# A change to a kernel

A Trainium2 kernel in Tile. Each change is traced through the code before it is run; then its result is given, and at the end why.

## The inputs

From the reference program:

~~~python
D_MODEL = 1024
BATCH = 1
SEQ = 512
DEPTH = 1
CHUNK = 64
Q_BLOCK = 128
SB_HEADS = 8
SB_HEAD_DIM = 64
SB_WIDTH = SB_HEADS * SB_HEAD_DIM
SSM_WIDTH = D_MODEL // 2
SSM_GROUP = 16
SSM_GROUPS = SSM_WIDTH // SSM_GROUP
SSM_STATE = 64
DT_MIN = 1e-3
DT_MAX = 1e-1
FFN_HIDDEN = ((8 * D_MODEL // 3 + 255) // 256) * 256
IN_SPLITS = (SB_WIDTH, 2 * SB_WIDTH, 3 * SB_WIDTH, 3 * SB_WIDTH + SSM_WIDTH,
             3 * SB_WIDTH + SSM_WIDTH + D_MODEL)
IN_COLS = 3 * SB_WIDTH + SSM_WIDTH + 2 * D_MODEL
N_MOD = 6
DEEPNORM_ALPHA = (2 * DEPTH) ** 0.25
DEEPNORM_BETA = (8 * DEPTH) ** -0.25
LN_EPS = 1e-5
kernel_name = "hybrid_sb_s5_deepnorm_adaln"
_first_inputs = setup_inputs
_narrow_inputs = setup_inputs
~~~

The reference program's inputs, by name, type and shape:

~~~text
x: float32 [1, 512, 1024]
c: float32 [1, 1024]
w_ada: float32 [1, 1024, 6144]
b_ada: float32 [1, 6144]
w_in: float32 [1, 1024, 4096]
w_sb_up: float32 [1, 512, 1024]
ssm_a_re: float32 [1, 32, 64]
ssm_a_im: float32 [1, 32, 64]
ssm_log_dt: float32 [1, 32]
ssm_b_re: float32 [1, 32, 64, 16]
ssm_b_im: float32 [1, 32, 64, 16]
ssm_c_re: float32 [1, 32, 16, 64]
ssm_c_im: float32 [1, 32, 16, 64]
ssm_d: float32 [1, 512]
w_glu: float32 [1, 512, 512]
b_glu: float32 [1, 512]
w_ssm_up: float32 [1, 512, 1024]
w_out: float32 [1, 1024, 1024]
ln1_g: float32 [1, 1024]
ln1_b: float32 [1, 1024]
w_ffn_in: float32 [1, 1024, 5632]
w_ffn_out: float32 [1, 2816, 1024]
ln2_g: float32 [1, 1024]
ln2_b: float32 [1, 1024]
~~~

## The kernel

This version passes the check below. Parts that the changes do not touch are left out, as marked.

~~~python
import math
from collections import deque
from contextlib import ExitStack, contextmanager
import numpy as np
import concourse.bacc as bacc
import concourse.bass as bass
import concourse.tile as tile
from concourse import mybir
from concourse.bass_utils import run_bass_kernel_spmd
from concourse.masks import make_identity
F32 = mybir.dt.float32
F32R = mybir.dt.float32r
I32 = mybir.dt.int32
AF = mybir.ActivationFunctionType
ALU = mybir.AluOpType
P = 128
S = 512
D = 1024
KC = D // P
NT = S // P
T = 4
NQ = 16
FH = 2816
NF = FH // P
ALPHA = 2.0 ** 0.25
EPS = 1e-5
BIG = 1e30
MAGIC = 1.5 * 2.0 ** 23
def _parts(x, bits):
    out = []
    for b in bits:
        m = 2.0 ** (b - 1 - math.floor(math.log2(abs(x))))
        out.append(math.floor(x * m) / m)
        x -= out[-1]
    return out + [float(np.float32(x))]
C1, C2, C3 = _parts(2 * math.pi, (8, 10))
C23 = float(np.float32(2 * math.pi - C1))
LN2A, LN2B = _parts(math.log(2.0), (14,))
NS = 53
NRAW = 8
NHI = 4
LATER = {**{("gate", i): 1 for i in range(9, 16)}, **{("up", i): 1 for i in range(4)}, ("out", 0): 1}
GPRE = 8
KEEP = 4
CUT = 3
PL = 5
TAIL = 256
ENG, FENG = "VGVVVGVGGGGVVGGG", "GGGV"
XE, BE, ME, HE = "VVVV", "VVVV", "VVAVAAAV", "VVVVVVVV"
LAST = 6
FIRST = 2
ND = (NF - FIRST) // 2
class Slots:
    def __init__(self, things):
        self.free = deque(things)
    def get(self):
        return self.free.popleft()
    def put(self, *things):
        self.free.extend(things)
def _build(tc, I, out):
    nc = tc.nc
    V, G = nc.vector, nc.gpsimd
    tt, ts, stt = V.tensor_tensor, V.tensor_scalar, V.scalar_tensor_tensor
    act, acopy = nc.scalar.activation, nc.scalar.copy
    cnt = [0]
    def nm(s):
        cnt[0] += 1
        return f"{s}_{cnt[0]}"
    names = ["first", "feed", "ssm", "qkv", "later", "attn", "gates", "mix", "ffn"]
    streams = {n: 100000 * (i + 1) for i, n in enumerate(names)}
    @contextmanager
    def prio(name):
        old = tc.cur_priority
        tc.cur_priority = streams[name]
        yield
        streams[name] = tc.cur_priority
        tc.cur_priority = old
    sig, lns = [], []
    @contextmanager
    def after(instrs):
        with ExitStack() as st:
            for i in instrs:
                st.enter_context(tc.issue_after(i.ins))
            yield
    def exp_table(instrs):
        with after(instrs):
            return nc.scalar.preload_act_table_set("natural_log_exp_and_others")
    const = tc.alloc_tile_pool(name="const", bufs=1)
    wp = tc.alloc_tile_pool(name="wp", bufs=2)
    psp = tc.alloc_tile_pool(name="psp", bufs=1, space=bass.MemoryType.PSUM)
    def ct(shape, s, dt=F32):
        return const.tile(shape, dt, tag=s, name=s)
    hbuf = [ct([P, KC, S], f"h{i}", F32R) for i in range(2)]
    hpairs = [[h[:, k, :] for h in hbuf] for k in range(KC)]
    places = deque(range(NS))
    tiles = {}
    def get(dt=F32):
        i = places.popleft()
        ap = const.tile([P, 512], dt, tag=f"s{i}", name=nm(f"s{i}"))
        tiles[id(ap)] = (i, ap)
        return ap
    def put(*aps):
        for ap in aps:
            places.append(tiles.pop(id(ap))[0])
    banks = [psp.tile([P, 512], F32, tag=f"b{i}", name=f"b{i}") for i in range(8)]
    def load(o, i):
        return tc.keep_in_program_order(nc.sync.dma_start(out=o, in_=i))
    def mm(o, lhsT, rhs, start, stop, **kw):
        return nc.tensor.matmul(o, lhsT, rhs, start=start, stop=stop, skip_group_check=True, **kw)
    def mm3(o, a, b, start, stop):
        r = mm(o, a[0], b[0], start, False)
        mm(o, a[0], b[1], False, False)
        mm(o, a[1], b[0], False, stop)
        return r
    def sub(dst, a, b, eng=V):
        return eng.tensor_tensor(dst, a, b, ALU.subtract)
    def split(x, n=512, eng=V, keep=False):
        h, l = get(F32R), get(F32R)
        acopy(h[:, :n], x[:, :n])
        sub(l[:, :n], x[:, :n], h[:, :n], eng)
        if not keep:
            put(x)
        return h, l
    def unit(view, a, b, eng=V):
        with prio("feed"):
            raw = wp.tile([P, D], F32, tag="raw", name=nm("raw"), bufs=NRAW)
            load(raw.rearrange("p (a b) -> p a b", a=a), view)
            hi = wp.tile([P, D], F32R, tag="whi", name=nm("whi"), bufs=NHI)
            lo = wp.tile([P, D], F32R, tag="wlo", name=nm("wlo"), bufs=NHI)
            acopy(hi, raw)
            if eng is None:
                act(lo, raw, AF.Copy, scale=-1.0)
                G.dma_start(out=lo, in_=raw, accum_op=ALU.add)
            else:
                sub(lo, raw, hi, eng)
        return hi.rearrange("p (a b) -> p a b", a=a), lo.rearrange("p (a b) -> p a b", a=a)
    def slot_unit(view, a, b, eng=V):
        raw = wp.tile([P, D], F32, tag="raw", name=nm("raw"), bufs=NRAW)
        load(raw.rearrange("p (a b) -> p a b", a=a), view)
        return [split(raw[:, h * 512:(h + 1) * 512], 512, eng, keep=True) for h in range(2)]
    def bc(ap, shape, axes):
        for a in axes:
            ap = ap.unsqueeze(a)
        return ap.to_broadcast(shape)
    rows128 = lambda ap: ap.rearrange("(k p) n -> p k n", p=P)
    w_in, w_glu, w_up, w_sb = rows128(I["w_in"]), rows128(I["w_glu"]), rows128(I["w_ssm_up"]), rows128(I["w_sb_up"])
    w_o, w_f, w_d, w_ada = rows128(I["w_out"]), rows128(I["w_ffn_in"]), rows128(I["w_ffn_out"]), rows128(I["w_ada"])
    cv = ct([P, KC], "cv")
    bfm = ct([P, 48], "bfm")
    xs = [[get(), get()] for _ in range(NT)]
    spar_, sbc_ = get(), [get(), get()]
    spar = spar_[:, 0:64]
    with prio("first"):
        for i in range(NT):
            for j in range(2):
                load(xs[i][j], I["x"][i * P:(i + 1) * P, j * 512:(j + 1) * 512])
            if i == 1:
                load(cv, I["c_t"])
                load(bfm, I["b_ada_t"])
                load(spar, I["ssm_s"])
    nc.scalar.preload_act_table_set("natural_log_exp_and_others")
    ident = ct([P, P], "ident")
    make_identity(nc, ident)
    ones = ct([P, P], "ones")
    G.memset(ones, 1.0)
    cst = ct([P, 5], "cst")
    V.memset(cst[:, 0:1], 1.0)
    V.memset(cst[:, 1:2], EPS)
    V.memset(cst[:, 2:3], math.pi / 2)
    V.memset(cst[:, 3:4], -math.pi / 2)
    V.memset(cst[:, 4:5], 0.0)
    one_c, eps_c, hpi_c, nhpi_c, zero_c = (cst[:, i:i + 1] for i in range(5))
    ca = ct([P, KC], "ca")
    caz = ct([P, KC, 32], "caz")
    V.memset(caz, 0.0)
    act(ca, cv, AF.Exp, scale=-1.0)
    V.tensor_scalar_add(ca, ca, 1.0)
    V.reciprocal(ca, ca)
    V.tensor_mul(ca, ca, cv)
    V.tensor_copy(caz[:, :, 0:1], ca.unsqueeze(2))
    for j in (1, 4):
        V.tensor_scalar_add(bfm[:, j * 8:j * 8 + 8], bfm[:, j * 8:j * 8 + 8], 1.0)
    bview = bfm.rearrange("p (j k) -> p j k", j=6)
    def ada_acc(dst, src, n, init=None):
        m = D // n
        for k in range(KC):
            if k % m == 0:
                raw = wp.tile([P, D], F32, tag="raw", name=nm("ra"), bufs=NRAW).rearrange("p (k n) -> p k n", k=m)
                load(raw, src[:, k:k + m, :])
            r_ = raw[:, k % m, :]
            if k == 0 and init is None:
                ts(dst, r_, ca[:, 0:1], None, ALU.mult)
            else:
                stt(dst, r_, ca[:, k:k + 1], init if k == 0 else dst, ALU.mult, ALU.add)
    def ada_gate(j, i, dst):
        col = j * D + i * 256
        G.memset(dst, 0.0)
        load(dst[0:1, :], I["b_ada"][0:1, col:col + 256])
        ada_acc(dst, w_ada[:, :, col:col + 256], 256, dst)
    def ada_gate_pe(j, i, dst):
        col = j * D + i * 256
        G.memset(dst, 0.0)
        load(dst[0:1, :], I["b_ada"][0:1, col:col + 256])
        o = bk.get()
        for k0 in (0, 4):
            raw = wp.tile([P, D], F32, tag="raw", name=nm("ra"), bufs=NRAW).rearrange("p (k n) -> p k n", k=4)
            load(raw, w_ada[:, k0:k0 + 4, col:col + 256])
            for g in range(4):
                mm(o[32 * g:32 * g + 32, 0:256], caz[:, k0 + g, :], raw[:, g, :], k0 == 0, k0 == 4, tile_position=(0, 32 * g))
        tt(dst, o[:, 0:256], dst, ALU.add)
        bk.put(o)
    def bcast(name):
        g = []
        for i in range(2):
            x_ = get()
            load(x_, I[name][0:1, i * 512:(i + 1) * 512].partition_broadcast(P))
            g.append(x_)
        return g
    def norm_stats(halves, pre=()):
        st = wp.tile([P, 4, 6], F32, tag="st", name=nm("st"), bufs=4)
        mv = wp.tile([P, 4], F32, tag="mv", name=nm("mv"), bufs=8)
        for i, x in enumerate(halves):
            V.bn_stats(st[:, i, :], x)
        V.bn_aggr(mv[:, 0:2], st[:, 0:len(halves)].rearrange("p a b -> p (a b)"))
        with after(pre):
            act(mv[:, 2:3], mv[:, 1:2], AF.Ln, bias=eps_c)
            lns.append(act(mv[:, 2:3], mv[:, 2:3], AF.Exp, scale=-0.5))
        stt(mv[:, 3:4], mv[:, 0:1], -1.0, mv[:, 2:3], ALU.mult, ALU.mult)
        return mv[:, 0:1], mv[:, 2:3], mv[:, 3:4]
    def cols(slot, widths):
        o, r = 0, []
        for w in widths:
            r.append(slot[:, o:o + w])
            o += w
        assert o <= 512
        return r
    with prio("first"):
        stats = [norm_stats(x) for x in xs]
        for j in range(2):
            for i in range(NT):
                mu, rstd, nmr = stats[i]
                if j:
                    act(xs[i][j], xs[i][j], AF.Identity, bias=nmr, scale=rstd)
                else:
                    ts(xs[i][j], xs[i][j], mu, rstd, ALU.subtract, ALU.mult)
        pu, pq = banks[0:4], banks[4:6]
        hT = hpairs
    mods = {}
    ws_ = {}
    def prep(kc):
        with prio("first"):
            if kc < 2 or kc % 2 == 0:
                n = 1 if kc < 2 else 2
                raws = {}
                kk = KC // n
                for m in range(2):
                    for k in range(0, KC, kk):
                        raw = wp.tile([P, D], F32, tag=("whi", "wlo")[m], name=nm("wa"), bufs=NHI)
                        raws[k, m] = raw.rearrange("p (k n) -> p k n", n=n * P)
                for k in range(0, KC, step := kk // 2 if n == 1 else kk):
                    for m in range(2):
                        k1 = k - k % kk
                        load(raws[k1, m][:, k - k1:k - k1 + step], w_ada[:, k:k + step, m * D + kc * P:m * D + (kc + n) * P])
                pa = banks[6]
                nk = KC * n // 2
                for k in range(nk):
                    for g in range(4):
                        k_ = k if n == 2 else (g % 2) * nk + k
                        r = k_ % kk
                        mm(pa[32 * g:32 * g + 32, 0:P], caz[:, k_, :], raws[k_ - r, g // 2][:, r, g % n * P:g % n * P + P],
                           k == 0, k == nk - 1, tile_position=(0, 32 * g))
                ac = get()
# ... lines 273 to 292 left out
            for i in range(NT):
                nc.tensor.transpose(tp[:, i * P:(i + 1) * P], xs[i][kc // 4][:, (kc % 4) * P:(kc % 4 + 1) * P], ident)
            h = hT[kc]
            hf = get()
# ... lines 297 to 302 left out
            if kc % 4 == 3:
                put(*[x[kc // 4] for x in xs])
            ws_[kc] = wu_, wq_
    def ramp(kc):
        if kc + 1 < KC:
            prep(kc + 1)
        with prio("first"):
            (wu_, wq_), h = ws_.pop(kc), hT[kc]
            f, l = kc == 0, kc == KC - 1
            for m in range(T):
                tok = [a.rearrange("p (j l) -> p l j", l=T)[:, m, :] for a in h]
                mm3(pu[m], tok, wu_, f, l)
            for m in range(2):
                mm3(pq[m], [a[:, m * P:(m + 1) * P] for a in wq_], h, f, l)
            put(*wu_, *wq_)
# ... lines 318 to 320 left out
    def rounded(e, n, x, by, less=0.0):
        e.tensor_scalar(n, x, by, less, ALU.mult, ALU.subtract)
        e.tensor_scalar(n, n, MAGIC, MAGIC, ALU.add, ALU.subtract)
    def reduce_angle(e, p_, n, parts, less=0.125):
        rounded(e, n, p_, 1.0 / (2 * math.pi), less)
        for c in parts:
            e.scalar_tensor_tensor(p_, n, -c, p_, ALU.mult, ALU.add)
# ... lines 328 to 341 left out
    def sincos(sn, cs, a):
        for o, b in ((sn, nhpi_c), (cs, zero_c)):
            act(o, a, AF.Abs, bias=b)
            sins.append(act(o, o, AF.Sin, scale=-1.0, bias=hpi_c))
# ... lines 346 to 426 left out
    def fbank():
        fcnt[0] += 1
        return banks[6 + fcnt[0] % 2]
    def fm_one(view, h, K=KC, o=None, eng=V):
        w = unit(view, K, P, eng) if K == KC else view
        o = fbank() if o is None else o
        for kc in range(K):
            mm3(o, [x[:, kc, :] for x in w], h[kc], kc == 0, kc == K - 1)
        return o
    qT, kT, vT = ([get() for _ in range(4)] for _ in range(3))
    gm_acc, sf_acc = [], []
    gpre = [get() for _ in range(GPRE)]
    gs, gb = [], []
    def evac_q(p_, i, dst, scale):
        with prio("feed"):
            act(dst[i], p_, AF.Copy, scale=scale)
    U = [get() for _ in range(4)]
    with prio("first"):
        for l in range(T):
            for s in range(4):
                src = pu[l][:, s * P:(s + 1) * P].rearrange("p (q c) -> p q c", q=4)
                dst = U[s].rearrange("p (q l c) -> p q l c", q=4, l=T)[:, :, l, :]
                acopy(dst, src) if s % 2 else V.tensor_copy(dst, src)
    for m in range(2):
        evac_q(pq[m], m, qT, 0.125)
    bk = Slots(banks[0:6])
    sA, sB = slice(0, 64), slice(64, 128)
    def cmul_part(dst, x, y, z, w, op, nl, eng=V):
        a_, b_ = get(), get()
        a, b = (x_[:, :64 * nl].rearrange("p (q l c) -> p q l c", q=4, l=nl) for x_ in (a_, b_))
        eng.tensor_tensor(a, x, y, ALU.mult)
        eng.tensor_tensor(b, z, w, ALU.mult)
        eng.tensor_tensor(dst[sA][..., 0, :], a[sA], b[sA], op)
        eng.tensor_tensor(dst[sB][..., 1, :], a[sB], b[sB], op)
        put(a_, b_)
    def ssm_slice(s):
        q4 = slice(4 * s, 4 * s + 4)
        sn, cs = tabs[s]
        shb = [P, 4, T, 16]
        bl_ = [get(), get()]
        bl = [x.rearrange("p (q l g c) -> p q l g c", q=4, l=T, g=2) for x in bl_]
        for x in bl_:
            G.memset(x, 0.0)
        wr_, wi_ = bc(wbr[:, q4], shb, [3]), bc(wbi[:, q4], shb, [3])
        br_, bi_ = bc(b_re[:, q4], shb, [2]), bc(b_im[:, q4], shb, [2])
        cmul_part(bl[0], wr_, br_, wi_, bi_, ALU.subtract, T)
        cmul_part(bl[1], wr_, bi_, wi_, br_, ALU.add, T)
        LT = []
        for i in range(2):
            pt = bk.get()
            for q in range(4):
                nc.tensor.transpose(pt[:, q * P:(q + 1) * P], bl[i][:, q].rearrange("p l g c -> p (l g c)"), ident)
            LT.append(get())
            acopy(LT[i], pt)
            bk.put(pt)
        pt = bk.get()
        for q in range(4):
            nc.tensor.transpose(pt[:, q * P:(q + 1) * P], U[s][:, q * P:(q + 1) * P], ident)
        UT = get()
        acopy(UT, pt)
        bk.put(pt)
        put(U[s])
        shc = [P, 4, 5, 16]
        ce = []
        for i in range(2):
            x_ = wp.tile([P, D], F32, tag="raw", name=nm("ce"), bufs=NRAW)[:, 0:640]
            G.memset(x_, 0.0)
            ce.append(x_.rearrange("p (q l g c) -> p q l g c", q=4, l=5, g=2))
        l5 = [bc(x[:, q4, 0:5], shc, [3]) for x in (lre, lim, nre, nim)]
        cr_, ci_ = bc(c_re[:, q4], shc, [2]), bc(c_im[:, q4], shc, [2])
        cmul_part(ce[0], l5[0], cr_, l5[1], ci_, ALU.subtract, 5, G)
        cmul_part(ce[1], l5[3], cr_, l5[2], ci_, ALU.add, 5, G)
        pd = bk.get()
        bb = [get(), get()]
        for i in range(2):
            acopy(bb[i].rearrange("p (q l c) -> p q l c", q=4, l=T),
                  bc(bl[i][:, :, T - 1].rearrange("p q g c -> p q (g c)"), [P, 4, T, 32], [2]))
        put(*bl_)
        for q in range(4):
            for i in range(2):
                mm(pd[:, q * P:(q + 1) * P], bb[i][:, q * P:(q + 1) * P],
                   ce[i][:, q, 0:T].rearrange("p l g c -> p (l g c)"), i == 0 and q == 0, i == 1)
        put(*bb)
        Dm = get()
        G.memset(Dm, 0.0)
        D3 = as4(Dm)
        for l in range(T):
            rows = slice(32 * l, 32 * l + 32)
            acopy(D3[rows, :, 32 * l:P], as4(pd)[rows, :, 0:P - 32 * l])
        bk.put(pd)
        for q in range(4):
            stt(D3[:, q, :], ident, dsk[:, 4 * s + q:4 * s + q + 1], D3[:, q, :], ALU.mult, ALU.add)
        Sre, Sim = bk.get(), bk.get()
        for q in range(4):
            qs = slice(q * P, (q + 1) * P)
            mm(Sre[:, qs], LT[0][:, qs], UT[:, qs], q == 0, True)
            mm(Sim[:, qs], LT[1][:, qs], UT[:, qs], q == 0, True)
        put(*LT)
        rt = get()
        acopy(as4(rt), bc(mg[:, q4, 4], [P, 4, P], [2]))
        V.memset(as4(rt)[:, :, 0:1], 0.0)
        b1, b2, b3, b4 = (get() for _ in range(4))
        g1, g2, g3, g4 = b1, b2, b3, b4
        tt(g1, Sre, cs, ALU.mult)
        tt(g2, Sim, sn, ALU.mult)
        tt(g1, g1, g2, ALU.add)
        tt(g3, Sim, cs, ALU.mult)
        tt(g4, Sre, sn, ALU.mult)
        tt(g3, g3, g4, ALU.subtract)
        bk.put(Sre, Sim)
        V.tensor_tensor_scan(g2, rt, g1, 0.0, ALU.mult, ALU.add)
        V.tensor_tensor_scan(g4, rt, g3, 0.0, ALU.mult, ALU.add)
        xr, xi = get(), get()
        V.memset(as4(xr)[:, :, 0:1], 0.0)
        V.memset(as4(xi)[:, :, 0:1], 0.0)
        tt(g1, g2, cs, ALU.mult)
        tt(g3, g4, sn, ALU.mult)
# ... lines 544 to 548 left out
        py = bk.get()
        for q in range(4):
            qs = slice(q * P, (q + 1) * P)
            mm(py[:, qs], xr[:, qs], ce[0][:, q, 1:5].rearrange("p l g c -> p (l g c)"), q == 0, False)
            mm(py[:, qs], xi[:, qs], ce[1][:, q, 1:5].rearrange("p l g c -> p (l g c)"), False, False)
            mm(py[:, qs], UT[:, qs], Dm[:, qs], False, True)
        put(xr, xi, UT, Dm)
        y_ = get()
        acopy(y_.rearrange("p (l q c) -> p l q c", l=T, q=4), py.rearrange("p (q l c) -> p l q c", q=4, l=T))
        bk.put(py)
        return y_
    def qk_tile(i):
        o = fm_one(w_in[:, :, 256 + P * i:256 + P + P * i], hT, eng=None)
        if i < 2:
            evac_q(o, 2 + i, qT, 0.125)
        else:
            evac_q(o, i - 2, kT, 1.0)
    def v_tiles(i):
        us = [unit(w_in[:, k:k + 4, 1024 + 256 * i:1280 + 256 * i], 4, 256, None) for k in (0, 4)]
        for m2 in range(2):
            o = fbank()
            for m in range(2):
                tk = slice((2 * m2 + m) * P, (2 * m2 + m + 1) * P)
                for kc in range(KC):
                    mm3(o[:, m * 256:(m + 1) * 256], [a[:, tk] for a in hT[kc]],
                        [x[:, kc % 4, :] for x in us[kc // 4]], kc == 0 and m == 0, kc == KC - 1)
            with prio("feed"):
                for h in range(2):
                    acopy(vT[2 * i + h].rearrange("p (k c) -> p k c", k=NT)[:, 2 * m2:2 * m2 + 2, :],
                          o.rearrange("p (m c) -> p m c", m=2)[:, :, h * P:(h + 1) * P])
    def gate_w(i):
        col = (3072, 2048)[i // 8] + P * (i % 8)
        return w_in[:, :, col:col + P]
    glu_w = [w_glu[:, :, 128 * m:128 * m + 256] for m in (0, 2)]
    up_w = [[w[:, :, 256 * i:256 * i + 256] for w in (w_up, w_sb)] for i in range(4)]
    def gate_tile(i, eng):
        lst = (gs, gb)[i // 8]
        o = fm_one(gate_w(i), hT, eng=eng)
        with prio("feed"):
            g = gpre.pop(0) if gpre else get()
            acopy(g, o)
        lst.append(g)
    with prio("ssm"):
        ys = []
    dense = [lambda i=i: qk_tile(i) for i in range(6)] + [lambda i=i: v_tiles(i) for i in range(2)]
    for s in range(4):
        with prio("ssm"):
            ys.append(ssm_slice(s))
        with prio("qkv"):
            for f in dense[2 * s:2 * s + 2]:
                f()
    put(spar_, *sbc_, *spp)
    HALVES = [(0, [(384, [(0, 0, 256), (1, 256, 128)])]),
              (256, [(512, [(0, 0, 256), (1, 256, 256)]), (384, [(2, 0, 256), (3, 256, 128)])])]
    HEAD = slice(0, 64), slice(64, 128)
    attnT = []
    last_exp = []
    def half_head(a, q_, k_, kl, vs, at, q0, layout, Z):
        rows = HEAD[a]
        q2_, k2_ = q_[a], k_[a]
        first = lambda kb: max(q0, kb * P)
        loc = {kb: (i, o, w) for i, (n, bl) in enumerate(layout) for kb, o, w in bl}
        kbs = sorted(loc)
        for kb in kbs:
            i, o, w = loc[kb]
            ks, qs = slice(kb * P, kb * P + P), slice(first(kb), q0 + 256)
            oz = Z[i][:, o:o + w]
            mm(oz, k2_[:, ks], q2_[:, qs], o == 0, False)
            mm(oz, kl[a][:, ks], q2_[:, qs], False, False)
        twice = lambda x: x.unsqueeze(1).to_broadcast([P, 2, x.shape[-1]])
        blocks = [z.rearrange("p (b c) -> p b c", c=256) for z in Z]
        mm(blocks[-1][:, :, 0:P], bigI, twice(negtri), False, False)
        L = []
        for i, (n, bl) in enumerate(layout):
            e = get()
            ef = e[:, :n]
            ts(ef, Z[i][:, :n], 40.0, None, ALU.min)
            act(ef, ef, AF.Exp)
            act(ef, ef, AF.Ln, bias=one_c)
            tt(ef, Z[i][:, :n], ef, ALU.max)
            L.append(split(e, n))
        for i, (n, bl) in enumerate(layout):
            for l in L[i]:
                mm(Z[i][:, :n], negtri, l[:, :n], False, False)
        for p_ in range(2):
            last = L[-1][p_]
            if len(Z) > 1:
                mm(Z[0][:, 0:256], negones, L[0][p_][:, 256:512], False, False)
                mm(blocks[0], negones, twice(last[:, 0:256]), False, False)
                mm(blocks[0][:, :, P:256], negones, twice(last[:, 256:384]), False, p_ == 1)
            mm(Z[-1][:, P:256], negones, last[:, 256:384], False, p_ == 1)
        for l in L:
            put(*l)
        W = []
        for i, (n, bl) in enumerate(layout):
            e = get()
            last_exp.append(act(e[:, :n], Z[i][:, :n], AF.Exp))
            W.append(split(e, n, G))
        pa = Z[0][:, 0:256]
        for kb in kbs:
            i, o, w = loc[kb]
            vt = vs[a][:, kb * P:(kb + 1) * P]
            for p_ in range(2):
                mm(pa[:, first(kb) - q0:], vt, W[i][p_][:, o:o + w], kb == 0 and p_ == 0, kb == kbs[-1] and p_ == 1)
# ... lines 653 to 658 left out
    def later(at):
        with prio("later"):
            for _ in range(LATER.get(at, 0)):
                i = len(pieces)
                pieces.append(at)
                if i % 2 == 0:
                    (gm_acc if i < 4 else sf_acc).append(get())
                if i < 4:
                    ada_gate(2, i, gm_acc[i // 2][:, i % 2 * 256:i % 2 * 256 + 256])
                    continue
                j = i - 4
                ada_acc(sf_acc[j // 2][:, j % 2 * 256:j % 2 * 256 + 256], w_ada[:, :, 3 * D + j * 256:3 * D + j * 256 + 256], 256)
# ... lines 671 to 706 left out
    with prio("mix"):
        for y_ in ys:
# ... lines 709 to 711 left out
            for l in range(T):
                nc.tensor.transpose(pt[:, l * P:(l + 1) * P], y_[:, l * P:(l + 1) * P], ident)
            x_ = get()
            acopy(x_.rearrange("p (j l) -> p l j", l=T), pt.rearrange("p (l j) -> p l j", l=T))
            bk.put(pt)
            put(y_)
            yT.append(x_)
    def sigmoid(o, i, **kw):
        with after(gelus + crit):
            sig.append(act(o, i, AF.Sigmoid, **kw))
# ... lines 722 to 799 left out
        def ln1_block(i):
            tk = slice(i * P, (i + 1) * P)
            z = []
            for h in range(2):
                p_ = po[i][h]
                z_ = get()
                tt(z_, p_, gmx[h], ALU.mult)
                bk.put(p_)
                if h:
                    (V, G)[XE[i] == "G"].tensor_tensor(z_, xr[i][h], z_, ALU.add)
                else:
                    stt(z_, xr[i][h], ALPHA, z_, ALU.mult, ALU.add)
                put(xr[i][h])
                z.append(z_)
            mu, rstd, nmr = norm_stats(z, [pre])
            act(z[1], z[1], AF.Identity, bias=nmr, scale=rstd)
            tt(z[1], z[1], l1g[1], ALU.mult)
            (V, G)[BE[i] == "G"].tensor_tensor(z[1], z[1], l1b[1], ALU.add)
            stt(z[0], z[0], mu, l1g[0], ALU.subtract, ALU.mult)
            stt(z[0], z[0], rstd, l1b[0], ALU.mult, ALU.add)
            x1.append(z)
            mu, rstd, nmr = norm_stats(z, [pre])
            for h in range(2):
                n1 = get()
                if h:
                    act(n1, z[h], AF.Identity, bias=nmr, scale=rstd)
                else:
                    ts(n1, z[h], rstd, nmr, ALU.mult, ALU.add)
                tp = bk.get()
                for k in range(4):
                    nc.tensor.transpose(tp[:, k * P:(k + 1) * P], n1[:, k * P:(k + 1) * P], ident)
                for k in range(4):
                    kc = 4 * h + k
                    ks = slice(k * P, (k + 1) * P)
                    if ME[2 * i + h] == "V":
                        ts(n1[:, ks], tp[:, ks], sfx[:, 1, kc:kc + 1], sfx[:, 0, kc:kc + 1], ALU.mult, ALU.add)
                    else:
                        act(n1[:, ks], tp[:, ks], AF.Identity, bias=sfx[:, 0, kc:kc + 1], scale=sfx[:, 1, kc:kc + 1])
                bk.put(tp)
                src = n1.rearrange("p (k n) -> p k n", k=4)
                hi, lo = (x[:, 4 * h:4 * h + 4, tk] for x in hbuf)
                acopy(hi, src)
                sub(lo, src, hi, (V, G)[HE[2 * i + h] == "G"])
                hf[h, i] = n1
        proj([0, 1])
        ps = bk.get()
        for j in range(16):
            mm(ps[:, j:j + 1], sf_acc[j // 4][:, j % 4 * P:j % 4 * P + P], ones[:, 0:1], j == 0, True)
        sfx = ct([P, 2, KC], "sfx")
        tt(sfx, ps[:, 0:16].rearrange("p (j k) -> p j k", j=2), bview[:, 3:5, :], ALU.add)
        bk.put(ps)
        put(*sf_acc)
        proj([2, 3])
        for x in mg2:
            put(*x)
        for k in range(KEEP):
            for x in wo[k]:
                put(*x)
        for i in range(NT):
            with prio("first"):
                ln1_block(i)
        put(*l1g, *l1b)
    with prio("ffn"):
        first, wx = [], []
        for i in range(FIRST):
            for c in (0, FH):
                view = w_f[:, :, c + P * i:c + P * i + P]
                if len(first) < 2:
                    w = unit(view, KC, P, (V, G)[FENG[len(first)] == "G"])
                    w = [[x[:, k, :] for x in w] for k in range(KC)]
                else:
                    pair = slot_unit(view, KC, P, (V, G)[FENG[len(first)] == "G"])
                    wx += pair
                    w = [[x[:, k % 4 * P:k % 4 * P + P] for x in pair[k // 4]] for k in range(KC)]
                first.append(w)
        part = [get() for _ in range(FIRST)]
        def first_half(n0):
            ts_ = slice(n0, n0 + 256)
            for i in range(FIRST):
                o = bk.get()
                for c in range(2):
                    for kc in range(KC):
                        mm3(o[:, 256 * c:256 * c + 256], first[2 * i + c][kc], [x[:, ts_] for x in h2[kc]],
                            kc == 0 and c == 0, kc == KC - 1)
                g = part[i][:, ts_]
                with after(lns[-1:]):
                    act(g, o[:, 0:256], AF.Silu)
                tt(g, o[:, 256:512], g, ALU.mult)
                bk.put(o)
        half = lambda k0, n0: [[x[:, n0:n0 + 256] for x in h2[k]] for k in range(k0, k0 + 4)]
        def piece(dp, c, k0):
            with prio("feed"):
                raw = wp.tile([P, D], F32, tag="raw", name=nm("raw"), bufs=NRAW)
                col = c + P * (FIRST + 2 * dp)
                load(raw.rearrange("p (a b) -> p a b", a=4), w_f[:, k0:k0 + 4, col:col + 256])
            return raw
        def plus(x, y):
            with prio("feed"):
                r = wp.tile([P, D], F32, tag="raw", name=nm("raw"), bufs=NRAW)
                tt(r, x, y, ALU.add)
            return r
        def operand(x):
            with prio("feed"):
                hi = wp.tile([P, D], F32R, tag="whi", name=nm("whi"), bufs=NHI)
                lo = wp.tile([P, D], F32R, tag="wlo", name=nm("wlo"), bufs=NHI)
                acopy(hi, x)
                sub(lo, x, hi)
            return hi, lo
        def product(o, x, h, first):
            w = operand(x)
            for q in range(2):
                for k in range(4):
                    cs = slice(k * 256 + q * P, k * 256 + q * P + P)
                    mm3(o[:, q * 256:q * 256 + 256], [x_[:, cs] for x_ in w], h[k], first and q == 0 and k == 0, k == 3)
        def split_h(fs, scale=1.0):
            r = []
            for kp in range(2):
                h, l = get(F32R), get(F32R)
                held.extend((h, l))
                for j, f in enumerate(fs):
                    src = f.rearrange("p (k n) -> p k n", k=4)[:, 2 * kp:2 * kp + 2]
                    h_, l_ = (x.rearrange("p (k n) -> p k n", k=2)[:, :, j * P:(j + 1) * P] for x in (h, l))
                    act(h_, src, AF.Copy, scale=scale)
                    stt(l_, src, scale, h_, ALU.mult, ALU.subtract)
                r += [[x[:, k * 256:k * 256 + 256] for x in (h, l)] for k in range(2)]
            return r
        held = []
        def combine():
            hN, hM, hB, hD = [], [], [], []
            for j in range(2):
                n, m, t, u = (get() for _ in range(4))
                sub(n, hf[0, j], hf[0, j + 2])
                tt(m, hf[1, j + 2], n, ALU.add)
                sub(t, hf[1, j + 2], hf[0, j + 2])
                sub(u, m, hf[1, j])
                put(*(hf[h, i] for h in range(2) for i in (j, j + 2)))
                for l, x_ in zip((hN, hM, hB, hD), (n, m, t, u)):
                    l.append(x_)
            r = split_h(hN), split_h(hM, -1.0), split_h(hB), split_h(hD)
            put(*hN, *hM, *hB, *hD)
            return r
        dps = [{} for _ in range(ND)]
        silus = []
        def silu(x):
            with after(lns[-1:]):
                silus.append(act(x, x, AF.Silu))
        def p_x1(dp):
            d = dps[dp]
            d["a"], d["c"] = piece(dp, 0, 0), None
            d["X"], d["c1"] = bk.get(), get()
            product(d["X"], d["a"], half(0, 0), True)
            acopy(d["c1"], d["X"])
        def p_b(dp):
            d = dps[dp]
            d["b"] = piece(dp, 0, 4)
            o = bk.get()
            product(o, d["b"], half(4, 0), True)
            tt(d["c1"], o, d["c1"], ALU.add)
            bk.put(o)
            silu(d["c1"])
        first_half(0)
        for dp in range(2):
            p_x1(dp)
        for dp in range(2):
            p_b(dp)
        first_half(256)
        hN, hM, hB, hD = combine()
        for x in wx:
            put(*x)
        acts, spent = [], []
        gfx = gmx
        for g in part:
            h_ = split(g)
            acts.append(lambda m, h_=h_: [x[:, m * P:(m + 1) * P] for x in h_])
            spent.append(list(h_))
        for dp in range(ND):
            d, nxt = dps[dp], 2 <= dp + 1 < ND
            c_, d_ = piece(dp, FH, 0), piece(dp, FH, 4)
            s1 = plus(c_, d_)
            s2 = plus(s1, d["a"])
            product(d["X"], s2, hM, False)
            v = get()
            acopy(v, d["X"])
            y = bk.get()
            product(y, s1, hN, True)
            product(d["X"], plus(d["a"], c_), hB, False)
            w = get()
            acopy(w, d["X"])
            tt(w, y, w, ALU.add)
            if nxt:
                p_x1(dp + 1)
            product(d["X"], d_, hD, False)
            stt(d["c1"], d["X"], -1.0, d["c1"], ALU.mult, ALU.mult)
            bk.put(d["X"])
            if nxt:
                p_b(dp + 1)
            product(y, plus(s2, d["b"]), half(4, 256), False)
            tt(v, y, v, ALU.add)
            bk.put(y)
            silu(v)
            stt(v, w, -1.0, v, ALU.mult, ALU.mult)
            put(w)
            d["f"] = d["c1"], v
            if 2 <= dp < 6:
                j = dp - 2
                ada_gate_pe(5, j, gfx[j // 2][:, j % 2 * 256:j % 2 * 256 + 256])
            if dp == 6:
                for j in range(2):
                    p_ = bk.get()
                    mm(p_, ones, gfx[j], True, True)
                    act(gfx[j], p_, AF.Identity, bias=one_c)
                    bk.put(p_)
        put(*held)
        def parts(dp):
            h_ = [split(f) for f in dps[dp]["f"]]
            for q in range(2):
                acts.append(lambda m, q=q: [x[:, q * 256 + m % 2 * P:q * 256 + m % 2 * P + P] for x in h_[m // 2]])
            spent.extend([[], [x for y in h_ for x in y]])
        with after(silus[-1:]):
            for m in range(NT):
                for h in range(2):
                    act(x1[m][h], x1[m][h], AF.Copy, scale=ALPHA)
        pf = [[bk.get(), bk.get()] for i in range(NT)]
        for kc in range(NF - LAST):
            if kc == len(acts):
                parts((kc - FIRST) // 2)
            w = unit(w_d[:, kc:kc + 1, :], 1, D)
            for m in range(NT):
                for h in range(2):
                    mm3(pf[m][h], acts[kc](m),
                        [x[:, 0, h * 512:(h + 1) * 512] for x in w], kc == 0, False)
            put(*spent[kc])
        l2g, l2b = bcast("ln2_g"), bcast("ln2_b")
        order, ws = [], {}
        for kc in range(NF - LAST, NF):
            if kc == len(acts):
                parts((kc - FIRST) // 2)
            view = w_d[:, kc:kc + 1, :]
            if kc < NF - NHI:
                ws[kc] = slot_unit(view, 1, D)
                order.append(kc)
            else:
                w = unit(view, 1, D)
                ws[kc] = [[x[:, 0, h * 512:(h + 1) * 512] for x in w] for h in range(2)]
                order.insert(kc - NF + NHI if kc < NF - 1 else LAST, kc)
        pre = exp_table(silus[-1:])
        zl, tail = get(), slice(512 - TAIL, 512)
        tt(zl[:, tail], pf[NT - 1][1][:, tail], gfx[1][:, tail], ALU.mult)
        tt(zl[:, tail], zl[:, tail], x1[NT - 1][1][:, tail], ALU.add)
        for m in range(NT):
            end = m == NT - 1
            z = [get(), zl if end else get()]
            pieces = [(0, 0, 512)] + ([(1, 0, 512 - TAIL), (1, 512 - TAIL, TAIL)] if end else [(1, 0, 512)])
            for h, c0, n in pieces:
                p_ = (pf[0][0] if c0 else pf[m][h])[:, c0:c0 + n]
                for kc in order:
                    mm3(p_, acts[kc](m),
                        [x[:, c0:c0 + n] for x in ws[kc][h]], c0 > 0 and kc == order[0], kc == order[-1])
            for h, c0, n in pieces:
                z_, p_ = z[h][:, c0:c0 + n], (pf[0][0] if c0 else pf[m][h])[:, c0:c0 + n]
                if c0:
                    tt(p_, p_, gfx[h][:, c0:c0 + n], ALU.mult)
                    tt(z_, p_, z_, ALU.add)
                else:
                    tt(z_, p_, gfx[h][:, c0:c0 + n], ALU.mult)
                    tt(z_, z_, x1[m][h][:, c0:c0 + n], ALU.add)
            mu, rstd, nmr = norm_stats([z[h][:, c0:c0 + n] for h, c0, n in pieces], [pre])
            if not end:
                for h in range(2):
                    act(z[h], z[h], AF.Identity, bias=nmr, scale=rstd)
                    tt(z[h], z[h], l2g[h], ALU.mult)
                    G.tensor_tensor(z[h], z[h], l2b[h], ALU.add)
                    load(out[m * P:(m + 1) * P, h * 512:(h + 1) * 512], z[h])
            else:
# ... lines 1074 to 1083 left out
    psp.release()
    wp.release()
    const.release()
def _arrays(inputs):
# ... lines 1088 to 1092 left out
    dsk = np.tile(g["ssm_d"][0].reshape(NQ, 32).T, (T, 1))
    bc = [pairs(g["ssm_b_re"][0]), pairs(g["ssm_b_im"][0]),
          pairs(g["ssm_c_re"][0].transpose(0, 2, 1)), pairs(g["ssm_c_im"][0].transpose(0, 2, 1))]
    return {
        "x": c(g["x"][0]),
        "c_t": c(g["c"][0].reshape(KC, P).T),
# ... lines 1099 to 1116 left out
def kernel(**inputs):
    arrays = _arrays(inputs)
    nc = bacc.Bacc("TRN2", target_bir_lowering=False, num_devices=1)
    I = {n: nc.dram_tensor(n, a.shape, mybir.dt.from_np(a.dtype), kind="ExternalInput").ap() for n, a in arrays.items()}
    out = nc.dram_tensor("out", (S, D), F32, kind="ExternalOutput").ap()
    with tile.TileContext(nc, schedule_with_timeline_sim=True) as tc:
        _build(tc, I, out)
    r = run_bass_kernel_spmd(nc, [arrays], core_ids=[0])
    return r.results[0]["out"].reshape(1, S, D)
~~~

## The check

Each version is built for the chip and then run in the instruction-level simulator with its race detector on. The run must end, and the outputs must be finite and agree with the reference within bounds. A version can fail by a data race, a semaphore race, a deadlock, NaN or inf, wrong values, a read of memory that it has not written, or a refusal by the build. The simulator fills memory that was never written with NaN and refuses most reads of bytes that still belong to an earlier tile. Tile gives a tile its slot at its first write; tiles of one tag take their slots in the order in which the code first writes them, while other ready work may be reordered; a deadlock over slots is found when the kernel is built. The race detector takes semaphore waits and drains, with what follows from them, as order. Queue order serves between TensorE's matmuls and transposes, except in the row-tile case below; on another engine it does not order a compute instruction's write after an earlier compute instruction's read, whatever the distance. It also counts as data races, when nothing orders them, two engines on one PSUM bank and 32-partition quadrant, reads included; two matmuls from different row tiles of one tiling mode into one bank and quadrant; and two Pool instructions in which different Q7 cores both read or both write the same 16 partitions, the cores being counted from each operand's start partition. A wait on an engine's compute instruction covers its earlier compute instructions. Most reads of SBUF or PSUM bytes last written under another tensor's name are refused, padding included.

## Change 1, to the kernel above

~~~diff
--- before.py
+++ after.py
@@ -103,6 +103,11 @@
         for ap in aps:
             places.append(tiles.pop(id(ap))[0])
     banks = [psp.tile([P, 512], F32, tag=f"b{i}", name=f"b{i}") for i in range(8)]
+    pieces_of = {"w": deque(range(4)), "ra": deque([4, 5]), "ce": deque([6, 7])}
+    def piece_of(kind, name):
+        i = pieces_of[kind][0]
+        pieces_of[kind].rotate(-1)
+        return wp.tile([P, D], F32, tag=f"raw{i}", name=nm(name), bufs=1)
     def load(o, i):
         return tc.keep_in_program_order(nc.sync.dma_start(out=o, in_=i))
     def mm(o, lhsT, rhs, start, stop, **kw):
@@ -123,7 +128,7 @@
         return h, l
     def unit(view, a, b, eng=V):
         with prio("feed"):
-            raw = wp.tile([P, D], F32, tag="raw", name=nm("raw"), bufs=NRAW)
+            raw = piece_of("w", "raw")
             load(raw.rearrange("p (a b) -> p a b", a=a), view)
             hi = wp.tile([P, D], F32R, tag="whi", name=nm("whi"), bufs=NHI)
             lo = wp.tile([P, D], F32R, tag="wlo", name=nm("wlo"), bufs=NHI)
@@ -135,7 +140,7 @@
                 sub(lo, raw, hi, eng)
         return hi.rearrange("p (a b) -> p a b", a=a), lo.rearrange("p (a b) -> p a b", a=a)
     def slot_unit(view, a, b, eng=V):
-        raw = wp.tile([P, D], F32, tag="raw", name=nm("raw"), bufs=NRAW)
+        raw = piece_of("w", "raw")
         load(raw.rearrange("p (a b) -> p a b", a=a), view)
         return [split(raw[:, h * 512:(h + 1) * 512], 512, eng, keep=True) for h in range(2)]
     def bc(ap, shape, axes):
@@ -185,7 +190,7 @@
         m = D // n
         for k in range(KC):
             if k % m == 0:
-                raw = wp.tile([P, D], F32, tag="raw", name=nm("ra"), bufs=NRAW).rearrange("p (k n) -> p k n", k=m)
+                raw = piece_of("ra", "ra").rearrange("p (k n) -> p k n", k=m)
                 load(raw, src[:, k:k + m, :])
             r_ = raw[:, k % m, :]
             if k == 0 and init is None:
@@ -203,7 +208,7 @@
         load(dst[0:1, :], I["b_ada"][0:1, col:col + 256])
         o = bk.get()
         for k0 in (0, 4):
-            raw = wp.tile([P, D], F32, tag="raw", name=nm("ra"), bufs=NRAW).rearrange("p (k n) -> p k n", k=4)
+            raw = piece_of("ra", "ra").rearrange("p (k n) -> p k n", k=4)
             load(raw, w_ada[:, k0:k0 + 4, col:col + 256])
             for g in range(4):
                 mm(o[32 * g:32 * g + 32, 0:256], caz[:, k0 + g, :], raw[:, g, :], k0 == 0, k0 == 4, tile_position=(0, 32 * g))
@@ -489,7 +494,7 @@
         shc = [P, 4, 5, 16]
         ce = []
         for i in range(2):
-            x_ = wp.tile([P, D], F32, tag="raw", name=nm("ce"), bufs=NRAW)[:, 0:640]
+            x_ = piece_of("ce", "ce")[:, 0:640]
             G.memset(x_, 0.0)
             ce.append(x_.rearrange("p (q l g c) -> p q l g c", q=4, l=5, g=2))
         l5 = [bc(x[:, q4, 0:5], shc, [3]) for x in (lre, lim, nre, nim)]
@@ -598,6 +603,7 @@
             for f in dense[2 * s:2 * s + 2]:
                 f()
     put(spar_, *sbc_, *spp)
+    pieces_of["w"].extend([6, 7])
     HALVES = [(0, [(384, [(0, 0, 256), (1, 256, 128)])]),
               (256, [(512, [(0, 0, 256), (1, 256, 256)]), (384, [(2, 0, 256), (3, 256, 128)])])]
     HEAD = slice(0, 64), slice(64, 128)
@@ -859,6 +865,7 @@
             with prio("first"):
                 ln1_block(i)
         put(*l1g, *l1b)
+    pieces_of["w"] = pieces_of["ra"] = deque(range(NRAW))
     with prio("ffn"):
         first, wx = [], []
         for i in range(FIRST):
@@ -889,13 +896,13 @@
         half = lambda k0, n0: [[x[:, n0:n0 + 256] for x in h2[k]] for k in range(k0, k0 + 4)]
         def piece(dp, c, k0):
             with prio("feed"):
-                raw = wp.tile([P, D], F32, tag="raw", name=nm("raw"), bufs=NRAW)
+                raw = piece_of("w", "raw")
                 col = c + P * (FIRST + 2 * dp)
                 load(raw.rearrange("p (a b) -> p a b", a=4), w_f[:, k0:k0 + 4, col:col + 256])
             return raw
         def plus(x, y):
             with prio("feed"):
-                r = wp.tile([P, D], F32, tag="raw", name=nm("raw"), bufs=NRAW)
+                r = piece_of("w", "raw")
                 tt(r, x, y, ALU.add)
             return r
         def operand(x):
~~~

### Trace

1. The diff, in order.
- After `banks`: `pieces_of` holds three deques, "w" = 0..3, "ra" = 4, 5, "ce" = 6, 7. `piece_of` takes the head index, rotates, and returns a [P, D] F32 tile of tag `raw{i}` with `bufs=1`.
- `unit` and `slot_unit`: raw tile from kind "w".
- `ada_acc` and `ada_gate_pe`: raw tile from "ra".
- `ssm_slice`: each `ce` from "ce".
- After `put(spar_, *sbc_, *spp)`: "w" gains 6 and 7.
- After `put(*l1g, *l1b)`: "w" and "ra" become one shared `deque(range(NRAW))`, 0..7.
- `piece` and `plus`: raw tile from "w".
- No bank, shape, engine or semaphore line changes.

2. Space and operands. Before, tag "raw" had 8 slots of 1024 × 4 = 4096 bytes per partition. After, eight tags have one slot of 4096 bytes each. The sum is 32 KiB both times, so there is no growth. The operands keep shape, dtype, engine and memory. This closes.

3. What does change is the choice of slot. With one tag of eight slots, a new tile could take whichever slot was free. With `bufs=1` per tag, a new tile must take the one slot of its index, and must wait until the previous tile of that index has had all its accessors. `rotate(-1)` walks the indices in strict turn, whether or not the tile there is still in use.

4. "ce" in `ssm_slice`. Slice 0 takes 6 and 7, slice 1 takes 6 and 7 again. Can slice 1 wait on something that comes later than itself? The printed readers of slice 0's `ce` are the `cmul_part` calls, the `pd` matmuls and the `py` matmuls, all written before slice 1's `G.memset(x_, 0.0)`. Nothing printed in slice 0 needs a `ce` of slice 1. Part of `ssm_slice` is left out, but `ce` is a local list there. The wait points backward, so the slices only lose overlap. Each `ce` is cleared by that memset under its new name before reading. This closes.

5. "ra" before the reset. `ada_acc` with n = 256 has m = 4, so it allocates at k = 0 and k = 4, tags 4 and 5. The last reader of the first tile is the `stt` at k = 3, which depends only on `dst` and `ca`. The next `ada_acc` finds 4 and 5 behind it in code order. The priority streams may reorder work, but a wait on earlier accessors that need no later raw tile does not cycle. No cycle is visible in the printed lines.

6. "w" before the reset. `unit` holds its raw tile only from `load` to `acopy` and the subtract (or the Copy plus accumulating DMA). `v_tiles` makes two units, qk tiles one each. A tile waits on the unit four allocations earlier, whose readers need only `whi`/`wlo` slots, and those have NHI = 4 as before. After the four SSM slices the deque has just moved on by some number of turns. Appending 6 and 7 gives six indices in some order, and their earlier `ce` owners end with the `py` matmuls. Users in left-out lines (`proj`, the attention section) cannot be counted, but the reset below makes their count irrelevant afterwards.

7. The FFN section after the reset. The deque is fresh, so the order is 0, 1, ..., 7. Allocations in the order of the code:
- FIRST = 2 with `c in (0, FH)` gives four weights. `len(first) < 2` sends two to `unit`: tags raw0, raw1. The other two go to `slot_unit`: raw2, raw3.
- `first_half(0)` allocates no raw tile; it uses banks and `part`.
- `p_x1(0)`: `d["a"]` = raw4. `p_x1(1)`: `d["a"]` = raw5.
- `p_b(0)`: `d["b"]` = raw6. `p_b(1)`: `d["b"]` = raw7.
- `first_half(256)` uses banks and `part`, and `combine` and the `split` of `part` use `get()`, so no raw tile. `product` calls `operand`, which uses whi and wlo only.

All eight tags are used once, and the deque's head is 0 again.

8. Loop trip dp = 0, with ND = (22 − 2) // 2 = 10.
- `c_, d_ = piece(dp, FH, 0), piece(dp, FH, 4)`: raw0, raw1. Their old owners were the first two units, finished by their splits. No block.
- `s1 = plus(c_, d_)`: raw2. `s2 = plus(s1, d["a"])`: raw3. Their old owners are the two `slot_unit` raws, read only by `split`. No block.
- `product(y, s1, hN, True)` allocates no raw tile.
- `product(d["X"], plus(d["a"], c_), hB, False)`: `plus` calls `piece_of("w", "raw")`, whose head is now 4. So `r` has tag raw4.

9. Who owns raw4? `d["a"]` of dp = 0, from step 7. The instruction is `tt(r, x, y, ALU.add)` with `x` = that same `d["a"]`. The new tile `r` gets its slot at its first write, which is this add. The slot is free only when every accessor of `d["a"]` has run, and this add is one of them. So the add waits for a release that waits for the add.

10. Is there a way out? Could `d["a"]` have been released earlier? No: the add reads it by name, so the release depends on it. Could `r` take another slot? No: tag raw4 has `bufs=1`. Could a "ra" use shift the count? `ada_gate_pe` runs only under `2 <= dp < 6`, after this point, and `ada_acc` has no call between the reset and here. Could trip 0 call `p_x1` first? `nxt` is `2 <= dp + 1`, false at dp = 0, and that call also stands later.

11. The kernel before the change did not meet this. The eight slots then held `a0, a1, b0, b1, c_, d_, s1, s2`, and the ninth tile took the slot of `s1`, free once `operand(s1)` had read it. With fixed turns the ninth tile falls on `a0` instead.

12. Remaining places. In later trips the same kind of clash could arise, since `d["a"]` and `d["b"]` live long while the turn advances; none is reached. No unordered access is introduced, as releases still order each tag's owners.

13. Weighing. Steps 4 to 6 close without a fault in the printed code. Step 9 is a cycle of one instruction with itself, independent of the schedule, found when slots are assigned at build. The forecast is a deadlock over slot raw4 at the third `plus` of trip dp = 0.

Verdict before the run: it deadlocks (chance of passing: 2 in 100).

### Result

The version deadlocked.

~~~text
DeadlockException: Deadlock detected!
Tile raw_784_4878 (needed by I-4879, InstDMACopy from kernel.py::112) is waiting for a slot of tag 'raw6' of pool 'wp' (bufs=1); all of that tag's slots are held by raw_732_4481.
Tile raw_775_4783 (needed by I-4784, InstTensorTensor from kernel.py::906) is waiting for a slot of tag 'raw4' of pool 'wp' (bufs=1); all of that tag's slots are held by raw_724_4417.
Tile raw_781_4845 (needed by I-4846, InstTensorTensor from kernel.py::906) is waiting for a slot of tag 'raw5' of pool 'wp' (bufs=1); all of that tag's slots are held by raw_728_4449.
If the tiles on a line above must be live at the same time, raise bufs= for their tag or give some of them another tag.
  line 1129, in kernel: with tile.TileContext(nc, schedule_with_timeline_sim=True) as tc:
~~~

## Trying a fix

Step 9 found it: raw_775 is the third `plus`, and raw_724 on raw4 is the `d["a"]` it reads. The same turn puts the fourth `plus`, raw_781, on raw_728 (trip 1's `d["a"]`, raw5), and trip 1's `c_`, raw_784, on raw_732 (trip 0's `d["b"]`, raw6).

~~~diff
--- before.py
+++ after.py
@@ -866,5 +866,5 @@
                 ln1_block(i)
         put(*l1g, *l1b)
-    pieces_of["w"] = pieces_of["ra"] = deque(range(NRAW))
+    pieces_of.update(w=deque(range(NRAW)), ra=deque([2, 3]), a=deque([4, 5]), b=deque([6, 7]), t=deque([0, 1, 2, 3, 2, 0]))
     with prio("ffn"):
         first, wx = [], []
@@ -897,5 +897,5 @@
         def piece(dp, c, k0):
             with prio("feed"):
-                raw = piece_of("w", "raw")
+                raw = piece_of("t" if c else "b" if k0 else "a", "raw")
                 col = c + P * (FIRST + 2 * dp)
                 load(raw.rearrange("p (a b) -> p a b", a=4), w_f[:, k0:k0 + 4, col:col + 256])
@@ -903,5 +903,5 @@
         def plus(x, y):
             with prio("feed"):
-                r = piece_of("w", "raw")
+                r = piece_of("t", "raw")
                 tt(r, x, y, ALU.add)
             return r
~~~

Each trip takes 0, 1, 2, 3, 2, 0: the third `plus` follows the last read of `s1`, the fourth that of `c_`. `a` and `b` alternate on 4, 5 and 6, 7, and `ada_gate_pe` takes 2, 3 after `s2` is dead. Every printed slot wait then points backward in the code, and space stays at eight slots. The remaining risk is a fault in left-out lines or one that the deadlock hid. Chance of passing: 90 in 100.

The patched version passed the check.

The run confirms that the patched version builds and passes; it was not run on a chip. The patch cures the fault: it changes which tags FFN tiles get from the third `plus` of trip 0 on, not what the check looks for. It gives up the single turn over all eight tags for `piece`, `plus` and `ada_gate_pe`: these are now bound to fixed pairs or to tags 0 to 3. No run tested the `ra=deque([2, 3])` part alone.

## Why change 1 failed

The deciding rule, from the message, is that a tile waits while all slots of its tag are held. With `bufs=1`, a tile whose first write reads the present owner of its tag can never get the slot, and neither can one whose wait leads back to its own first write. Before the change one tag had eight slots, so the third `plus` could take any freed one, such as that of `s1`.

On a chip. The build stops while the instructions are being ordered, so no program exists and nothing reaches a chip.

The trace in hindsight. Step 9 decided it, on the count of step 7, and the run of the patched version bears it out.

Step 12 is false: "none is reached". The second clash stands in the same trip, at `plus(s2, d["b"])`, and the third at trip 1's first `piece`. Those two also close a cycle of their own: `plus(s2, d["b"])` waits for dp = 1's `d["a"]`, whose adds need trip 1's `c_`, which waits for `d["b"]`, which that `plus` reads.

Step 4 also counts the `cmul_part` calls among the readers of `ce`; they write it, as `dst`, which does not change that step's result.

Steps 4 and 6 rested in part on left-out lines. The patched version leaves the `piece_of` turns before the reset as they were and passes, so no deadlock lay there.

To carry over. When one tag with several slots becomes single-slot tags handed out in rotation, number every allocation through the first loop trip and on into the next, and check that no tile is given the tag of a tile its own first write reads, or of one with a read still to come that itself waits, directly or through other slots, for the new tile.
